# A change to a kernel

A Trainium2 kernel in raw Bass. Each change is traced through the code before it is run; then its result is given, and at the end why.

## The inputs

From the reference program:

~~~python
D_MODEL = 2048
BATCH = 1
SEQ = 256
DEPTH = 1
HEAD_DIM = 128
N_HEADS_DIFF = 6
N_HEADS_MOBA = 4
N_HEADS_DIL = 6
N_SELF_HEADS = N_HEADS_DIFF + N_HEADS_MOBA + N_HEADS_DIL
W_DIFF = N_HEADS_DIFF * HEAD_DIM
W_MOBA = N_HEADS_MOBA * HEAD_DIM
W_DIL = N_HEADS_DIL * HEAD_DIM
MIX_WIDTH = W_DIFF + W_MOBA + W_DIL
DIFF_QK_DIM = HEAD_DIM // 2
Q_BLOCK = 128
MOBA_BLOCK = 256
MOBA_TOPK = 3
MOBA_Q_CHUNK = 64
DIL_PAIRS = ((128, 1), (512, 4), (2048, 16))
DIL_BLOCK = 128
N_BUCKETS = 32
REL_MAX_DIST = 2048
N_MEM = 256
N_MEM_HEADS = 4
MEM_WIDTH = N_MEM_HEADS * HEAD_DIM
D_FF = 5632
CONV_WIDTH = 3
NORM_EPS = 1e-6
NEG_INF = -1e30
MIX_WIDTH_2 = D_MODEL
NSA_HEADS = 8
NSA_KV_HEADS = 2
HEAD_DIM_2 = MIX_WIDTH_2 // 2 // NSA_HEADS
NSA_WIDTH = NSA_HEADS * HEAD_DIM_2
GQA_GROUP = NSA_HEADS // NSA_KV_HEADS
KV_WIDTH = NSA_KV_HEADS * HEAD_DIM_2
ROPE_DIM = HEAD_DIM_2 // 4
ROPE_THETA = 500000.0
CMP_LEN = 32
CMP_STRIDE = 16
CMP_HIDDEN = 2 * HEAD_DIM_2
SEL_LEN = 64
def setup_inputs(seed=0):
    out = dict(first_inputs(seed))
    for name, value in second_inputs(seed + 1).items():
        if name != "x":
            out[name + "_2"] = value
    return out
def setup_inputs(seed=0):
    import zlib
    import numpy as np
    out = dict(_drawn_inputs(seed))
    spreads = {}
    factors = {'g_mix': 2.874,
     'diff_subln': 4.049,
     'g_cross': 8.0,
     'g_mem': 8.0,
     'g_ffn': 3.803,
     'conv_b': 8.0,
     'ff1_pre_g_2': 4.503,
     'ff1_post_g_2': 6.37,
     'mix_pre_g_2': 3.498,
     'mix_post_g_2': 13.6,
     'cmp_pos_k_2': 8.0,
     'nsa_gate_b_2': 50.085,
     'conv_b_2': 3.144,
     'rg_b_a_2': 54.164,
     'rg_b_i_2': 40.398,
     'attn_out_g_2': 27.918,
     'rec_out_g_2': 27.885,
     'ff2_pre_g_2': 22.925,
     'ff2_post_g_2': 37.391,
     'ple_pre_g_2': 34.612,
     'ple_post_g_2': 25.516,
     'cmp_pos_v_2': 6.571}
    for name, (base, spread) in spreads.items():
        noise = np.random.default_rng([zlib.crc32(name.encode()), seed]).standard_normal(out[name].shape)
        drawn = base * np.exp(spread * noise) if base else spread * noise
        out[name] = __import__('jax').numpy.asarray(drawn.astype(out[name].dtype))
    for name, factor in factors.items():
        out[name] = (out[name] * factor).astype(out[name].dtype)
    return out
~~~

## The kernel

This version passes the check below. Parts that the changes do not touch are left out, as marked.

~~~python
import math
from contextlib import ExitStack
import numpy as np
import concourse.bass as bass
from concourse import mybir
F32 = mybir.dt.float32
F32R = mybir.dt.float32r
I32 = mybir.dt.int32
ALU = mybir.AluOpType
ACT = mybir.ActivationFunctionType
AX_X = mybir.AxisListType.X
P = 128
# ... lines 13 to 16 left out
FC = FF // P
# ... lines 18 to 38 left out
PHASES = [("w_in", 5, 8), ("w_in_b", 7, 8), ("w_out", 4, 8), ("w_ckv", 2, 8), ("w_cq", 1, 8), ("w_co", 4, 2),
          ("up", 22, 8), ("down", 4, 22), ("ff1_up", 22, 8), ("ff1_down", 4, 22),
          ("in_c", 1, 8), ("nsa", 9, 0), ("wo_a", 4, 4), ("wo_r", 4, 4),
          ("ff2_up", 22, 8), ("ff2_down", 4, 22), ("ple_gate", 4, 8), ("ple_proj", 4, 1)]
PH = {}
_u = _c = 0
for _name, _cbs, _upc in PHASES:
    PH[_name] = dict(name=_name, u0=_u, c0=_c, cbs=_cbs, upc=_upc)
# ... lines 47 to 144 left out
def program(nc, a, out):
    with ExitStack() as ctx:
# ... lines 147 to 165 left out
        HR = sb("HR", "h", [P, FC, 2, T], F32R)
# ... lines 167 to 171 left out
        S = sb("S", "s", [P, 2688])
# ... lines 173 to 177 left out
        acc = ctx.enter_context(nc.psum_tensor("acc", [P, 8, 512], F32))
# ... lines 179 to 183 left out
        t1_full, acc_free = sem("t1_full"), sem("acc_free")
# ... lines 185 to 227 left out
        def bank_of(g):
            return 4 * ((g + 1) % 2) if g < PH["in_c"]["c0"] else 4 * (g % 2)
        def t1_count(g):
            return g + 1 - (0 if g < 5 else 11 if g < 76 else 28)
        def stat_bank(ph):
            return (bank_of(ph["c0"]) + 4) % 8 + 3
# ... lines 234 to 242 left out
        NORMS = ["mix", "mem", "cross", "ffn", "final", "ff1_pre", "ff1_post", "mix_pre",
                 "attn", "rec", "mix_post", "ff2_pre", "ff2_post", "ple_pre", "ple_post"]
# ... lines 245 to 249 left out
        SRC = {n: 4 * i for i, n in enumerate(["ffn", "final", "ff1_pre", "mix_pre", "ff2_pre",
# ... lines 251 to 270 left out
        maps_of = [[m for m, (pp, _) in enumerate(maps) if pp == p] for p in range(16)]
# ... lines 272 to 305 left out
        T1R = sb("T1R", "t1", [P, 4, T], F32R)
        T2R = sb("T2R", "t2", [P, 4, T], F32R)
        XCH = [(T1R if c < 4 else T2R)[:, c % 4, :] for c in range(8)]
        XCL = [HR[:, c // 2, c % 2, :] for c in XC_LO]
        XC = HFc[:, OF + 8:OF + 16, :]
        LA = HFc[:, ZX:ZX + 8, :]
        IX = HF[:, CBR + 1616:CBR + 3664].rearrange("p (c t) -> p c t", t=T)
        A_ = OPF[:, 0:2048].rearrange("p (c t) -> p c t", t=T)
        SPC = [8, 16, 24, 32, 48]
        NSUM = [16, 40]
        block = ctx.enter_context(nc.Block())
        @block.sync
        def _(sp):
            def load_x(g):
                sp.dma_start(X[:, 4 * g:4 * g + 4, :], a["x"].rearrange("(c p) t -> p c t", p=P)[:, 4 * g:4 * g + 4, :])\
                  .then_inc(x_in[g], 16)
            def load(u, more, src):
                if u >= SLOTS:
                    sp.wait_ge(lo_done, more + (u - SLOTS + 1))
                s = u % SLOTS
                w = src.shape[-1]
                sp.dma_start(raw[:, s, :].rearrange("p (k n) -> p k n", n=w), src).then_inc(raw_full[s], 16)
            def stream(name, col, weight, rows=256, width=NB):
                ph = PH[name]
                def block(c, i):
                    for u in range(ph["upc"]):
                        w, first = weight(c), col(c, i)
                        if name == "w_in" and c == 0 and u < 4:
                            load_x(u)
                        src = w[u * rows:(u + 1) * rows, bass.ds(first, width)]
                        load(ph["u0"] + c * ph["upc"] + u, i * (2 * ph["upc"]),
                             src.rearrange("(k p) n -> p k n", p=P))
                run_blocks(sp, ph, block, peel=1 if name == "w_in" else 0)
            def plain(w, first=0):
                return (lambda c, i: i * (2 * NB) + (c * NB + first)), (lambda c: w)
            def pairs(g, u, first_u=0):
                return ((lambda c, i: i * NB + ((c // 2) * NB + (first_u if c % 2 else 0))),
                        (lambda c: u if c % 2 else g))
            stream("w_in", *plain(a["w_in"]))
            for s in range(56):
                cb, r = LATE_COLS[s // 8], s % 8
                load(PH["w_in_b"]["u0"] + s, 0,
                     a["w_in"][256 * r:256 * r + 256, NB * cb:NB * cb + NB].rearrange("(k p) n -> p k n", p=P))
            for s, (c, r) in enumerate(OUT_UNITS):
                load(PH["w_out"]["u0"] + s, 0,
                     a["w_out"][256 * r:256 * r + 256, NB * c:NB * c + NB].rearrange("(k p) n -> p k n", p=P))
            stream("w_ckv", *plain(a["w_ckv"]))
            stream("w_cq", *plain(a["w_cq"]))
            stream("w_co", *plain(a["w_co"]))
            stream("up", *pairs(a["w_up"], a["w_up"], FF))
            stream("down", *plain(a["w_down"]))
            stream("ff1_up", *pairs(a["ff1_w_gate_2"], a["ff1_w_up_2"]))
            stream("ff1_down", *plain(a["ff1_w_down_2"]))
            stream("in_c", *plain(a["w_in_2"], 1024))
            for s, unit in enumerate(STAGE):
                if unit[0] == "w":
                    _, _, col, u = unit
                    src = a["w_in_2"][256 * u:256 * u + 256, col:col + NB].rearrange("(k p) n -> p k n", p=P)
                elif unit[0] == "c":
                    src = a[("cmp_k_w1_2", "cmp_v_w1_2")[unit[1]]][512 * unit[2]:512 * unit[2] + 512, :]\
                        .rearrange("(l p) n -> p l n", p=P)
                elif unit[0] == "g":
                    src = a["w_in_2"][1024 * unit[1]:1024 * unit[1] + 1024, 2560:2560 + P].rearrange("(k p) n -> p k n", p=P)
                else:
                    src = a[("rg_w_a_2", "rg_w_i_2")[unit[1]]].rearrange("h i j -> i h j")
                load(PH["nsa"]["u0"] + s, 0, src)
            for name, row in (("wo_a", 0), ("wo_r", 1024)):
                for n in range(16):
                    c, u = n // 4, n % 4
                    load(PH[name]["u0"] + n, 0,
                         a["w_out_2"][row + 256 * u:row + 256 * u + 256, NB * c:NB * c + NB]
                         .rearrange("(k p) n -> p k n", p=P))
            stream("ff2_up", *pairs(a["ff2_w_gate_2"], a["ff2_w_up_2"]))
            stream("ff2_down", *plain(a["ff2_w_down_2"]))
            stream("ple_gate", *plain(a["w_ple_gate_2"]))
            stream("ple_proj", *plain(a["w_ple_proj_2"]))
            for g in range(4):
                sp.wait_ge(out_done, g + 1)
                sp.dma_start(out.rearrange("(c p) t -> p c t", p=P)[:, 4 * g:4 * g + 4, :],
                             X[:, 4 * g:4 * g + 4, :]).then_inc(out_stored, 16)
            sp.wait_ge(out_stored, 16 * 4)
        @block.tensor
        def _(pe):
            def stat(name, src, bank=7):
                pe.wait_ge(colsum_ready, N[name] + 1)
                pe.wait_ge(ones_set, 1)
# ... lines 392 to 397 stand in the diff
                chunks = 1024 // width
                def block(c, i):
                    g = ph["c0"] + c
                    if g == 1:
                        pe.wait_ge(rt_sb, 1)
                    if g >= 2:
                        pe.wait_ge(acc_free, i * 2 + (g - 1))
                    b = bank_of(g)
                    for u in range(ph["upc"]):
                        n = ph["u0"] + c * ph["upc"] + u
                        s = n % SLOTS
                        ready(u)
                        pe.wait_ge(lo_done, i * (2 * ph["upc"]) + (n + 1))
                        for k in range(chunks):
                            x = opr(chunks * u + k)
                            last = u == ph["upc"] - 1 and k == chunks - 1
                            first = u == 0 and k == 0
                            for t in range(tiles):
                                col = k * width + t * P
                                if t % 2 == 0 or first:
                                    pe.matmul(acc[:, b + t, :], wh[:, s, col:col + P], x,
                                              start=first, stop=False)
                                mm = pe.matmul(acc[:, b + t, 0:T], wl[:, s, col:col + P], x[:, 0, :],
                                               start=False, stop=last and t % 2 == 0)
                                if t % 2 == 1 and not first:
                                    mm = pe.matmul(acc[:, b + t, :], wh[:, s, col:col + P], x,
                                                   start=False, stop=last)
                        mm.then_inc(units_used, 1)
                    if norm and isinstance(i, int) and c == 0:
                        stat(norm, colsum, bank=stat_bank(ph))
                    if after:
                        after(c)
                run_blocks(pe, ph, block, peel=2 if after else 1 if norm else 0)
            def from_op(first, per_unit=2):
                return (lambda k: OPR[:, k, :, :]), (lambda u: pe.wait_ge(xs_lo, first + per_unit * (u + 1)))
            pe.wait_ge(tab_loaded, 48)
            pe.matmul(acc[0:16, 2, :], HF[0:32, 0:16], HF[0:32, 512:1024], start=True, stop=True).then_inc(rt_ps, 1)
            gemm("w_in", *from_op(XS["mix"]), norm="mix")
            pe.wait_ge(cst_loaded, 16)
            def unit(n, g, ks, first, last):
                s = n % SLOTS
                pe.wait_ge(lo_done, n + 1)
                for k in range(2):
                    for t in range(4):
                        col = k * NB + t * P
                        dst, w_hi, w_lo = shared_tile(g, t), wh[:, s, col:col + P], wl[:, s, col:col + P]
                        pe.matmul(dst, w_hi, ks[k][:, 0, :], start=first and k == 0 and t % 2 == 0, stop=False,
                                  skip_group_check=True)
                        pe.matmul(dst, w_hi, ks[k][:, 1, :], start=False, stop=False, skip_group_check=True)
                        mm = pe.matmul(dst, w_lo, ks[k][:, 0, :], start=False, stop=last and k == 1,
                                       skip_group_check=True)
                mm.then_inc(units_used, 1)
            def scores(p):
                h = HEADS[p]
                pe.wait_ge(a_q, p + 1)
                if p == 6:
                    pe.wait_ge(d_var, 3)
                for m in maps_of[p]:
                    if m >= 2:
                        pe.wait_ge(a_sb, m if p >= 6 else m - 1)
                    lo, hi = (64 * maps[m][1], 64 * maps[m][1] + 64) if h < 6 else (0, P)
                    q, k, b = Qrev[p % 2], HFc[:, KC[h], :], score_bank(m)
                    pe.matmul(acc[:, b, 0:256], q[lo:hi, 0:P], k[lo:hi, :], start=True, stop=True)
                    pe.matmul(acc[:, b, 256:384], q[lo:hi, P:T], k[lo:hi, 0:P],
                              start=True, stop=True).then_inc(a_s, 1)
                if 1 <= p < 6:
                    pe.wait_ge(a_pt, p)
                if p >= 1:
                    pe.wait_ge(v_nat, p)
                for kt in range(2):
                    mm = pe.transpose(turned_v(p)[:, kt * P:(kt + 1) * P],
                                      HFc[:, VC[h], kt * P:(kt + 1) * P], ident[:, :])
                mm.then_inc(v_tp, 1)
            def turn(p):
                pe.wait_ge(a_pn, p + 1)
                if p >= 1:
                    pe.wait_ge(a_pt, p)
                if p < 6:
                    pe.wait_ge(v_nat, p + 1)
                pe.transpose(acc[:, 6, 0:P], Pn[:, 0:P], ident[:, :])
# ... lines 478 to 489 left out
                          start=False, stop=True).then_inc(a_o, 1)
            def attention(step):
                p = place_of(step, lambda p: LAG[p] + 1)
                if p is not None:
                    values(p)
                p = place_of(step, lambda p: LAG[p])
                if p is not None:
                    turn(p)
                p = place_of(step, lambda p: 0)
                if p is not None:
                    scores(p)
                if step in (28, 31, 34):
                    j = (step - 28) // 3
                    pe.wait_ge(d_sq, j + 1)
                    pe.matmul(acc[:, 4 + j, :], ones[:, :], HF[:, DSQ + 512 * j:DSQ + 512 * (j + 1)],
                              start=True, stop=True).then_inc(d_ps, 1)
            for s in range(56):
                g, u = PH["w_in_b"]["c0"] + s // 8, s % 8
                if u == 0:
                    pe.wait_ge(acc_free, g - 1)
                unit(PH["w_in_b"]["u0"] + s, g, [OPR[:, 2 * u + k, :, :] for k in range(2)], u == 0, u == 7)
                attention(s)
            for s, (c, r) in enumerate(OUT_UNITS):
                g = PH["w_out"]["c0"] + c
                first, last = s in (0, 6, 16, 24), s in (13, 15, 23, 31)
                if first:
                    pe.wait_ge(acc_free, g - 1)
                pe.wait_ge(xs_lo, XS["attn1"] + (13 if r in (3, 4) else 9 if r >= 5 else 3))
                unit(PH["w_out"]["u0"] + s, g, [HR[:, OUT_AT[2 * r + k], :, :] for k in range(2)], first, last)
                attention(56 + s)
                if s == 25:
                    stat("mem", colsum)
            gemm("w_ckv", lambda k: OPR[:, k, :, :], lambda u: pe.wait_ge(xs_lo, XS["mem"] + 16))
            gemm("w_cq", lambda k: HR[:, k, :, :], lambda u: pe.wait_ge(xs_lo, XS["cross"] + 2 * (u + 1)))
            pe.wait_ge(acc_free, PH["w_cq"]["c0"])
            stat("cross", colsum, bank=stat_bank(PH["w_cq"]))
            pe.wait_ge(proj_out, 8)
            for n in range(2):
                for j in range(4):
                    h, kt = (4 * n + j) // 2, j % 2
                    mm = pe.transpose(acc[:, 6 + n, j * P:(j + 1) * P],
                                      HFc[:, MKV + 4 + h, kt * P:(kt + 1) * P], ident[:, :])
                mm.then_inc(m_vtp, 1)
            mv = HF[:, MV:MV + 1024].rearrange("p (h t d) -> p h t d", h=4, t=2)
            Pm = [S[:, 0:512], S[:, 512:1024]]
            PTm = [S[:, 1024:1536], S[:, 1536:2048]]
            def m_scores(h):
                if h >= 2:
                    pe.wait_ge(m_p, h - 1)
                for t in range(2):
                    mm = pe.matmul(acc[:, h % 2, t * T:(t + 1) * T], HFc[:, MQ + h, t * P:(t + 1) * P],
                                   HFc[:, MKV + h, :], start=True, stop=True)
                mm.then_inc(m_s, 1)
            def m_turn(h):
                pe.wait_ge(m_pn, h + 1)
                if h >= 2:
                    pe.wait_ge(m_pt, h - 1)
                for kt in range(2):
                    for t in range(2):
                        mm = pe.transpose(acc[:, 2 + h % 2, kt * T + t * P:kt * T + (t + 1) * P],
                                          Pm[h % 2][:, t * T + kt * P:t * T + (kt + 1) * P], ident[:, :])
                mm.then_inc(m_tp, 1)
            def m_values(h):
                pe.wait_ge(m_pt, h + 1)
                if h >= 2:
                    pe.wait_ge(xs_lo, XS["catt"] + h - 1)
                for kt in range(2):
                    mm = pe.matmul(acc[:, 4 + h % 2, 0:T], mv[:, h, kt, :], PTm[h % 2][:, kt * T:(kt + 1) * T],
                                   start=(kt == 0), stop=(kt == 1))
                mm.then_inc(m_o, 1)
            pe.wait_ge(m_vnat, 2)
            m_scores(0)
            for h in range(4):
                if h + 1 < 4:
                    m_scores(h + 1)
                m_turn(h)
                m_values(h)
            pe.wait_ge(xs_lo, XS["catt"] + 4)
            gemm("w_co", *from_op(XS["catt"]))
            def from_hidden(f):
# ... lines 570 to 579 stand in the diff
            vcn = HF[0:NCMP, NC + 30:NC + 286].rearrange("p (g d) -> p g d", g=2)
            vsw = HF[:, NV:NV + 1024].rearrange("p (b g t d) -> p b g t d", b=2, g=2, t=2)
            swap = HF[0:32, OF * T:OF * T + 32]
            def gate_unit(n, g, u):
                s = n % SLOTS
                pe.wait_ge(lo_done, n + 1)
                for k in range(8):
                    x, first, last = OPR[:, 8 * u + k, :, :], u == 0 and k == 0, u == 1 and k == 7
                    w_hi, w_lo, dst = wh[:, s, k * P:(k + 1) * P], wl[:, s, k * P:(k + 1) * P], shared_tile(g, 0)
                    pe.matmul(dst, w_hi, x[:, 0, :], start=first, stop=False, skip_group_check=True)
                    pe.matmul(dst, w_hi, x[:, 1, :], start=False, stop=False, skip_group_check=True)
                    mm = pe.matmul(dst, w_lo, x[:, 0, :], start=False, stop=last, skip_group_check=True)
                mm.then_inc(units_used, 1)
            def cmp_unit(n, c, u):
                s = n % SLOTS
                if u == 0:
                    pe.wait_ge(cb_lo, 2 - c)
                pe.wait_ge(lo_done, n + 1)
                for k in range(4):
                    l = 4 * u + k
                    bh = CBRT[:, 2 * c, l * 30:l * 30 + P]
                    bl = CBRT[:, 2 * c + 1, l * 30:l * 30 + P]
                    w_h, w_l = wh[:, s, k * T:(k + 1) * T], wl[:, s, k * T:(k + 1) * T]
                    pe.matmul(acc[:, 4 + c, 0:T], bh, w_h, start=(l == 0), stop=False)
                    pe.matmul(acc[:, 4 + c, 0:T], bl, w_h, start=False, stop=False)
                    mm = pe.matmul(acc[:, 4 + c, 0:T], bh, w_l, start=False, stop=(l == 31))
                mm.then_inc(units_used, 1)
            def gate_pairs(n, r):
                s = n % SLOTS
                pe.wait_ge(xc_lo, 8)
                pe.wait_ge(lo_done, n + 1)
                for j in range(4):
                    q = 4 * r + j
                    if q == 0:
                        pe.wait_ge(acc_free, g0 + 8)
                        pe.wait_ge(rope_rd, 7)
                    if q >= 3:
                        pe.wait_ge(r_sig, q - 2)
                    for t in range(2):
                        h = 2 * j + t
                        dst = acc[:, RG_BANKS[q], t * T:(t + 1) * T]
                        w_hi, w_lo = wh[:, s, h * P:(h + 1) * P], wl[:, s, h * P:(h + 1) * P]
                        pe.matmul(dst, w_hi, XCH[h], start=(t == 0), stop=False, skip_group_check=True)
                        pe.matmul(dst, w_hi, XCL[h], start=False, stop=False, skip_group_check=True)
                        mm = pe.matmul(dst, w_lo, XCH[h], start=False, stop=True, skip_group_check=True)
                    if j < 3:
                        mm.then_inc(r_ps, 1)
                mm.then_inc(units_used, 1)
            def n_scores(h):
                g = h // 4
                if h == 0:
                    pe.wait_ge(c_kv, 1)
                    pe.wait_ge(v_nat, 18)
                pe.wait_ge(rope_done, 5 if h < 4 else 6 if h < 6 else 7)
                if h >= 1:
                    pe.wait_ge(n_pt, h)
                q = HFc[:, h, :]
                for br, kc in ((0, 12 + g), (1, 16 + g)):
                    pe.matmul(acc[:, 4 + br, 0:P], q[:, 0:P], HFc[:, kc, 0:P], start=True, stop=True)
                    pe.matmul(acc[:, 4 + br, P:3 * P], q[:, P:T], HFc[:, kc, :], start=True, stop=True)
                for t in range(2):
                    mm = pe.matmul(acc[:, 4, 384 + NCMP * t:384 + NCMP * (t + 1)], q[:, t * P:(t + 1) * P],
                                   kTc[:, NCMP * g:NCMP * (g + 1)], start=True, stop=True)
                mm.then_inc(n_s, 1)
            def n_turn(h):
                pn = nsa_p[h % 2]
                pe.wait_ge(n_pn, h + 1)
                for br in range(2):
                    o = 416 * br
                    pe.transpose(acc[:, 4 + br, 0:P], pn[:, o:o + P], ident[:, :])
                    pe.transpose(acc[:, 4 + br, P:2 * P], pn[:, o + P:o + 2 * P], ident[:, :])
                    pe.transpose(acc[:, 4 + br, 2 * P:3 * P], pn[:, o + 2 * P:o + 3 * P], ident[:, :])
                for t in range(2):
                    mm = pe.transpose(acc[0:NCMP, 4 + t, 3 * P:4 * P],
                                      pn[:, 384 + NCMP * t:384 + NCMP * (t + 1)], ident[:, :])
                mm.then_inc(n_tp, 1)
            ptt = HF[:, NPT:NPT + 768].rearrange("p (b n) -> p b n", b=2)
            ptc = HF[0:NCMP, NPT + 768:NPT + 1024]
            def n_values(h):
                g = h // 4
# ... lines 660 to 669 left out
            def rope(step):
                if step in TURNS_OF_ROPE:
# ... lines 672 to 675 left out
                    else:
                        pe.wait_ge(acc_free, g0 + (0, 1, 1, 2, 3, 4, 4)[j])
# ... lines 678 to 688 left out
            def turn_values(b):
                if b == 0:
                    pe.wait_ge(rope_rd, 4)
                else:
                    pe.wait_ge(v_nat, 17)
                    pe.wait_ge(acc_free, g0 + 3)
                for j in range(4):
                    g, kt = j // 2, j % 2
                    mm = pe.transpose(acc[:, 7, j * P:(j + 1) * P],
                                      HFc[:, 14 + 4 * b + g, kt * P:(kt + 1) * P], ident[:, :])
                mm.then_inc(v_tp, 1)
            def compressed(step):
                if step == 47:
                    pe.wait_ge(v_nat, 18)
                    pe.wait_ge(c_gelu, 2)
                    for c in range(2):
                        for j in range(2):
                            mm = pe.transpose(acc[:, 7, (2 * c + j) * 30:(2 * c + j + 1) * 30],
                                              CHID[c][:, j * P:(j + 1) * P], ident[0:30, 0:30])
                    mm.then_inc(c_tp, 1)
                if step == 48:
                    pe.wait_ge(c_tps, 1)
                    pe.wait_ge(w2_loaded, 32)
                    for j in range(2):
                        pe.matmul(acc[:, 7, 0:30], W2[0][:, j * P:(j + 1) * P], CHIDT[:, 0, j, :],
                                  start=(j == 0), stop=(j == 1))
                    for g in range(2):
                        for j in range(2):
                            mm = pe.matmul(acc[0:NCMP, 7, P + g * P:P + (g + 1) * P],
                                           CHIDT[:, 1, j, NCMP * g:NCMP * (g + 1)],
                                           W2[1][:, j * P:(j + 1) * P], start=(j == 0), stop=(j == 1))
                    mm.then_inc(c_out, 1)
            for s, item in enumerate(STAGE):
                n = n0 + s
                if item[0] == "w":
                    _, e, _, u = item
                    first, last = u == (4 if e == 8 else 0), u == (3 if e == 8 else 7)
                    if first:
                        pe.wait_ge(acc_free, g0 + e - 1)
                    unit(n, g0 + e, [OPR[:, 2 * u + k, :, :] for k in range(2)], first, last)
                elif item[0] == "c":
                    cmp_unit(n, item[1], item[2])
                elif item[0] == "g":
                    if item[1] == 0:
                        pe.wait_ge(acc_free, g0 + 3)
                    gate_unit(n, g0 + 4, item[1])
                else:
                    gate_pairs(n, item[1])
                rope(s)
                if s in (25, 38):
                    turn_values((25, 38).index(s))
                compressed(s)
                if s == 50:
                    pe.wait_ge(c_kv, 1)
                    pe.wait_ge(gt_sig, 1)
                    for t in range(2):
                        mm = pe.transpose(acc[:, 7, 24 * t:24 * t + 24], HFc[0:24, ZG, t * P:(t + 1) * P],
                                          ident[0:24, 0:24])
                    mm.then_inc(gt_tp, 1)
                if s - 4 in NSTART:
                    n_values(NSTART.index(s - 4))
                if s - 3 in NSTART:
                    n_turn(NSTART.index(s - 3))
                if s in NSTART:
                    n_scores(NSTART.index(s))
            for n in range(16):
                c, u = n // 4, n % 4
                if u == 0:
                    pe.wait_ge(acc_free, PH["wo_a"]["c0"] + c - 1)
                pe.wait_ge(xs_lo, XS["nsa"] + 2 * u + 2)
                unit(PH["wo_a"]["u0"] + n, PH["wo_a"]["c0"] + c, [OPR[:, 8 + 2 * u + k, :, :] for k in range(2)],
                     u == 0, u == 3)
                if n == 1:
                    stat("attn", colsum)
            for n in range(16):
                c, u = n // 4, n % 4
                if u == 0:
                    pe.wait_ge(acc_free, PH["wo_r"]["c0"] + c - 1)
                pe.wait_ge(xs_lo, XS["nsa"] + 8 + 2 * u + 2)
                unit(PH["wo_r"]["u0"] + n, PH["wo_r"]["c0"] + c, [OPR[:, 2 * u + k, :, :] for k in range(2)],
# ... lines 769 to 778 stand in the diff
        @block.scalar
        def _(act):
            act.dma_start(vec[:, :], a["vec"]).then_inc(vec_loaded, 16)
            act.dma_start(SM[0:24, 56:57], a["gate_b"]).then_inc(gb_loaded, 16)
            act.dma_start(ident[:, :], a["cst"][:, 0:P]).then_inc(cst_loaded, 16)
            act.dma_start(HF[0:32, 0:16], a["table"]).then_inc(tab_loaded, 16)
            act.dma_start(HF[0:32, 512:1024], a["onehot"]).then_inc(tab_loaded, 16)
            act.dma_start(HF[0:16, 1024:1536], a["diag"]).then_inc(tab_loaded, 16)
            act.dma_start(T2[:, 0, :], a["lam"].rearrange("a n -> (a n)").partition_broadcast(P))\
               .then_inc(lam_loaded, 16)
            def split(u, i, upc=0):
                s = u % SLOTS
                act.wait_ge(raw_full[s], i * (2 * upc * 16 // SLOTS) + 16 * (u // SLOTS + 1))
                if u >= SLOTS:
                    act.wait_ge(units_used, i * (2 * upc) + (u - SLOTS + 1))
                act.activation(wh[:, s, :], raw[:, s, :], ACT.Copy).then_inc(hi_done, 1)
            def splits(ph, c, i, first=0, end=None):
                for u in range(first, end or ph["upc"]):
                    n = ph["u0"] + c * ph["upc"] + u + LEAD
                    if n < UNITS:
                        split(n, i, ph["upc"])
            def take(ph, c, i, tiles=4, used=None):
                g = ph["c0"] + c
                if used is None:
                    act.wait_ge(units_used, i * (2 * ph["upc"]) + (ph["u0"] + (c + 1) * ph["upc"]))
                else:
                    act.wait_ge(units_used, used)
                if g >= 1:
                    act.wait_ge(acc_free, i * 2 + g)
                b = bank_of(g)
                act.activation(T1[:, 0:tiles, :], acc[:, b:b + tiles, T:2 * T], ACT.Copy).then_inc(t1_full, 1)
            def gemm(name, after=lambda c, i: None, tiles=4, norm=None):
                ph = PH[name]
                def block(c, i):
                    if norm and isinstance(i, int) and c == 0:
                        std(norm)
                    else:
                        splits(ph, c, i)
                    take(ph, c, i, tiles)
                    after(c, i)
                run_blocks(act, ph, block, peel=1 if norm else 0)
            def std(name, dst=RSTD, factor=1.0):
                act.wait_ge(inv_ready, N[name] + 1)
                act.activation(dst[:, :], S[:, 2304:2304 + T], ACT.Sqrt, scale=factor * factor)\
                   .then_inc(rstd_ready, 1)
            def prep(src, gain, dst, norm=None, ph=None, sq=None):
                for c in range(DC):
                    if ph and c >= 6 and c % 2 == 0:
                        split(ph["u0"] + LEAD + c // 2 - 3, 0)
                    if norm == "cross" and c % 4 == 0:
                        act.wait_ge(acc_free, PH["w_out"]["c0"] + c // 4 + 1)
                    elif norm and c % 4 == 0:
                        act.wait_ge(ssq_src, SRC[norm] + c // 4 + 1)
                    act.activation(dst(c), src(c), ACT.Copy, scale=v(gain, c)).then_inc(xs_hi, 1)
                if ph:
                    for u in range(DC // 2 - 3, ph["upc"]):
                        split(ph["u0"] + LEAD + u, 0)
                        if sq:
                            square(sq, u - (DC // 2 - 3))
                    if sq:
                        square(sq, 3)
            def square(name, g):
                if g == 3:
                    act.wait_ge(sq_added, 3 * PRE[name] + 2)
                act.activation(SQ_AT[g], X[:, 4 * g:4 * g + 4, :].rearrange("p c t -> p (c t)"), ACT.Square)\
                   .then_inc(sq_done, 1)
            act.wait_ge(vec_loaded, 16)
            for u in range(DC // 2):
                if u % 2 == 0:
                    act.wait_ge(x_in[u // 2], 16)
                for c in (2 * u, 2 * u + 1):
                    act.activation(OPR[:, c, 0, :], X[:, c, :], ACT.Copy, scale=v("g_mix", c)).then_inc(xs_hi, 1)
                split(u, 0)
            act.wait_ge(rt_sb, 1)
            act.dma_start(rtab_dram.ap(), HF[0:16, 1536:2048]).then_inc(rt_out, 16)
            for u in range(DC // 2, DC // 2 + LEAD):
                split(u, 0)
                square("mix", u - DC // 2)
            act.wait_ge(lam_sum, 1)
            act.activation(SM[:, LAMS + 2:LAMS + 4], SM[:, LAMS:LAMS + 2], ACT.Exp).then_inc(lam_exp, 1)
# ... lines 859 to 866 left out
            def q_rev(p):
# ... lines 868 to 870 left out
                elif p == 6:
                    act.wait_ge(acc_free, PH["w_in_b"]["c0"] + 5)
                elif p == 12:
                    act.wait_ge(acc_free, PH["w_in_b"]["c0"] + 7)
# ... lines 875 to 893 left out
            def o_hi(p):
# ... lines 895 to 899 left out
                else:
                    act.activation(HR[:, OUT_AT[h], 0, :], src, ACT.Copy).then_inc(xs_hi, 1)
            def attention(step):
# ... lines 903 to 917 left out
                for j in range(3):
# ... lines 919 to 922 left out
                    if step == 32 + 3 * j:
                        act.wait_ge(d_mix, j + 1)
                        act.activation(HR[:, 2 * j:2 * j + 2, 0, :], sq.rearrange("p (c t) -> p c t", t=T), ACT.Copy)\
# ... lines 926 to 944 left out
            prep(lambda c: X[:, c, :], "g_cross", lambda c: HR[:, c, 0, :], "cross", PH["w_ckv"], "cross")
# ... lines 946 to 971 left out
            def ff_up(name, f, conv, norm):
                ph = PH[name]
                def pair(j, i):
# ... lines 975 to 997 left out
                    act.activation(HR[:, bass.ds(i * 4 + 4 * j, 4), 0, :], T2[:, :, :], ACT.Copy).then_inc(hid_hi, 1)
# ... lines 999 to 1003 left out
            std("final")
            prep(lambda c: X[:, c, :], "ff1_pre_g_2", lambda c: OPR[:, c, 0, :], "ff1_pre", PH["ff1_up"], "ff1_pre")
            ff_up("ff1_up", 1, False, "ff1_pre")
            gemm("ff1_down")
            std("ff1_post", factor=0.5)
            prep(lambda c: X[:, c, :], "mix_pre_g_2", lambda c: OPR[:, c, 0, :], "mix_pre", PH["in_c"], "mix_pre")
# ... lines 1010 to 1012 left out
            gemm("in_c", norm="mix_pre")
            n0, g0 = PH["nsa"]["u0"], PH["nsa"]["c0"]
# ... lines 1015 to 1051 left out
            for s in range(84):
# ... lines 1053 to 1075 left out
                if s == 49:
                    act.wait_ge(gb_loaded, 16)
                    act.wait_ge(acc_free, g0 + 5)
# ... lines 1079 to 1086 left out
                if s in CONV0:
                    act.wait_ge(acc_free, g0 + (6 if s < 60 else 7))
# ... lines 1089 to 1134 left out
            std("mix_post")
            prep(lambda c: X[:, c, :], "ff2_pre_g_2", lambda c: OPR[:, c, 0, :], "ff2_pre", PH["ff2_up"], "ff2_pre")
            ff_up("ff2_up", 2, False, "ff2_pre")
            gemm("ff2_down")
            std("ff2_post", factor=0.5)
            prep(lambda c: X[:, c, :], "ple_pre_g_2", lambda c: OPR[:, c, 0, :], "ple_pre", PH["ple_gate"], "ple_pre")
# ... lines 1141 to 1143 left out
            act.activation(HR[:, 8:10, 0, :], HF[:, 12288:12800].rearrange("p (c t) -> p c t", t=T),
# ... lines 1145 to 1149 left out
            gemm("ple_gate", gate_after, norm="ple_pre")
# ... lines 1151 to 1153 left out
        def _(dve):
# ... lines 1155 to 1167 left out
            def collect(ph, c, i, dst, tiles=4):
                g = ph["c0"] + c
                dve.wait_ge(t1_full, i * 2 + t1_count(g))
                b = bank_of(g)
                dve.tensor_tensor(dst, acc[:, b:b + tiles, 0:T], T1[:, 0:tiles, :], ALU.add).then_inc(acc_free, 1)
            def collected(ph, c, i):
                dve.wait_ge(acc_free, i * 2 + (ph["c0"] + c + 1))
            def gemm(name, evac, norm=None):
                ph = PH[name]
                def block(c, i):
                    if norm and isinstance(i, int) and c == 0:
                        fold(norm)
                        rstd(norm, bank=stat_bank(ph))
# ... lines 1181 to 1216 left out
            def rstd(name, width=D, bank=7, wait=True):
# ... lines 1218 to 1220 left out
                dve.tensor_scalar(var, acc[:, bank, 0:T], 1.0 / width, EPS, ALU.mult, ALU.add).then_inc(var_ready, 1)
# ... lines 1222 to 1326 left out
            def o_lo(p):
                if p >= 6:
                    at = OUT_AT[HEADS[p]]
                    dve.wait_ge(xs_hi, XS["attn1"] + 3 + p - 5)
                    dve.tensor_tensor(HR[:, at, 1, :], acc[:, 7, 0:T][:, ::-1],
                                      HR[:, at, 0, :].bitcast(F32), ALU.subtract).then_inc(xs_lo, 1)
            def sub_norm(step):
                for j in range(3):
# ... lines 1335 to 1347 left out
                    if step == 33 + 3 * j:
                        dve.wait_ge(xs_hi, XS["attn1"] + j + 1)
                        dve.tensor_tensor(HR[:, 2 * j:2 * j + 2, 1, :], sq.rearrange("p (c t) -> p c t", t=T),
                                          HR[:, 2 * j:2 * j + 2, 0, :].bitcast(F32), ALU.subtract).then_inc(xs_lo, 1)
            def evac_in(e):
                g, cb = PH["w_in_b"]["c0"] + e, LATE_COLS[e]
                dve.wait_ge(units_used, PH["w_in_b"]["u0"] + 8 * e + 8)
                dve.tensor_tensor(HFc[:, 4 * cb:4 * cb + 4, :], shared_tiles(g), bc(RSTD[:, :], 4), ALU.mult)\
                   .then_inc(acc_free, 1)
            def evac_out(c, s):
                dve.wait_ge(units_used, PH["w_out"]["u0"] + s + 1)
                x = X[:, 4 * c:4 * c + 4, :]
                dve.tensor_tensor(x, shared_tiles(PH["w_out"]["c0"] + c), x, ALU.add).then_inc(acc_free, 1)
# ... lines 1361 to 1390 left out
            prep(XS["cross"], lambda c: X[:, c, :], "g_cross", HR, PH["w_ckv"], sq="cross")
# ... lines 1392 to 1397 left out
            rstd("cross", bank=stat_bank(PH["w_cq"]))
# ... lines 1399 to 1426 left out
            def ff_up(name, f, conv, norm):
                ph = PH[name]
                def pair(j, i):
                    n = 11 * f + j + 1
                    if j == 0:
                        fold(norm)
                        rstd(norm, bank=stat_bank(ph))
# ... lines 1434 to 1459 left out
                    dve.tensor_tensor(HR[:, bass.ds(i * 4 + 4 * j, 4), 1, :], T2[:, :, :],
                                      HR[:, bass.ds(i * 4 + 4 * j, 4), 0, :].bitcast(F32), ALU.subtract)\
# ... lines 1462 to 1469 left out
            gemm("down", residual("final"))
            dve.wait_ge(ssq_src, SRC["final"] + 4)
            fold("final", X[:, 12:16, :])
            rstd("final")
# ... lines 1474 to 1481 left out
            prep_x(XS["ff1"], "ff1_pre_g_2", PH["ff1_up"], "ff1_pre", final_scale)
            ff_up("ff1_up", 1, False, "ff1_pre")
            gemm("ff1_down", to_y(Y, 0))
            dve.wait_ge(acc_free, PH["in_c"]["c0"])
            fold("ff1_post", Y[:, 12:16, :])
            rstd("ff1_post")
            prep_x(XS["mixp"], "mix_pre_g_2", PH["in_c"], "mix_pre",
                   post_norm(Y, 0, "ff1_post_g_2", ssq_src, SRC["mix_pre"]))
            gemm("in_c", scaled(8, RSTD, 8), norm="mix_pre")
            n0, g0 = PH["nsa"]["u0"], PH["nsa"]["c0"]
# ... lines 1492 to 1530 left out
            def rotate(j, chunk, bank):
# ... lines 1532 to 1536 left out
                dve.tensor_tensor(part, acc[0:32, bank, :].rearrange("p (c t) -> p c t", t=T),
# ... lines 1538 to 1599 left out
            def evac_stage(e, step):
# ... lines 1601 to 1603 left out
                dve.tensor_tensor(HFc[:, c:c + n, :], src, bc(RSTD[:, :], n), ALU.mult).then_inc(acc_free, 1)
# ... lines 1605 to 1691 left out
            for n in range(16):
                if n % 4 == 3:
# ... lines 1694 to 1696 left out
                    dve.tensor_tensor(HFc[:, 4 * c:4 * c + 4, :], shared_tiles(ph["c0"] + c), bc(RSTD[:, :], 4),
                                      ALU.mult).then_inc(acc_free, 1)
# ... lines 1699 to 1715 left out
            for n in range(16):
                if n % 4 == 3:
# ... lines 1718 to 1720 left out
                    dve.tensor_tensor(T2[:, :, :], shared_tiles(ph["c0"] + c), bc(RSTDM[:, :], 4), ALU.mult)\
                       .then_inc(acc_free, 1)
                    dve.wait_ge(acc_free, ph["c0"] + c + 1)
# ... lines 1724 to 1731 left out
            dve.wait_ge(acc_free, PH["ff2_up"]["c0"])
            fold("mix_post", HFc[:, 12:16, :])
            rstd("mix_post")
            prep_x(XS["ff2"], "ff2_pre_g_2", PH["ff2_up"], "ff2_pre",
                   post_norm(HFc, 0, "mix_post_g_2", ssq_src, SRC["ff2_pre"]))
            ff_up("ff2_up", 2, False, "ff2_pre")
            gemm("ff2_down", to_y(Y, 0))
            dve.wait_ge(acc_free, PH["ple_gate"]["c0"])
            fold("ff2_post", Y[:, 12:16, :])
            rstd("ff2_post")
            prep_x(XS["ple"], "ple_pre_g_2", PH["ple_gate"], "ple_pre",
                   post_norm(Y, 0, "ff2_post_g_2", ssq_src, SRC["ple_pre"]))
            dve.wait_ge(xs_hi, XS["p"] + 1)
            dve.tensor_tensor(HR[:, 8:10, 1, :], HF[:, 12288:12800].rearrange("p (c t) -> p c t", t=T),
                              HR[:, 8:10, 0, :].bitcast(F32), ALU.subtract).then_inc(xs_lo, 1)
            gemm("ple_gate", scaled(0, RSTD, 0, done=pg_pre), norm="ple_pre")
# ... lines 1748 to 1762 left out
        def _(gp):
# ... lines 1764 to 1786 left out
            squares("final", four(X, n=3), ssq_src, SRC["final"] + 1)
            squares("ff1_post", four(Y, n=3), acc_free, PH["ff1_down"]["c0"] + 1)
            squares("attn", four(HFc, OF, 1), n_of, 8, 0)
            squares("rec", four(HFc, OF + 8, 1), r_h, 1, 0)
            squares("mix_post", four(HFc, n=3), wo_done, 1)
            squares("ff2_post", four(Y, n=3), acc_free, PH["ff2_down"]["c0"] + 1)
# ... lines 1793 to 1797 left out
def kernel(**inputs):
# ... lines 1799 to 1811 left out
    arrays["vec"] = _np.ascontiguousarray(_np.concatenate(
        [_np.asarray(inputs[name]).reshape(-1, P) for name, _ in VECS], axis=0).T)
# ... lines 1814 to 1820 left out
~~~

## The check

Each version is built for the chip and then run in the instruction-level simulator with its race detector on. The run must end, and the outputs must be finite and agree with the reference within bounds. A version can fail by a data race, a semaphore race, a deadlock, NaN or inf, wrong values, a read of memory that it has not written, or a refusal by the build. The simulator fills memory that was never written with NaN and refuses most reads of bytes that still belong to an earlier tile. The race detector takes semaphore waits and drains, with what follows from them, as order. Queue order serves between TensorE's matmuls and transposes, except in the row-tile case below; on another engine it does not order a compute instruction's write after an earlier compute instruction's read, whatever the distance. It also counts as data races, when nothing orders them, two engines on one PSUM bank and 32-partition quadrant, reads included; two matmuls from different row tiles of one tiling mode into one bank and quadrant; and two Pool instructions in which different Q7 cores both read or both write the same 16 partitions, the cores being counted from each operand's start partition. A wait on an engine's compute instruction covers its earlier compute instructions. Most reads of SBUF or PSUM bytes last written under another tensor's name are refused, padding included.

## Change 1, to the kernel above

~~~diff
--- before.py
+++ after.py
@@ -392,6 +392,14 @@
                 pe.matmul(acc[:, bank, 0:T], ones[:, :], src, start=True, stop=True).then_inc(stat_ready, 1)
                 pe.wait_ge(var_ready, N[name] + 1)
             colsum = S[:, 1024:1280]
+            def keep_busy(n, x, bank):
+                for _ in range(n):
+                    pe.matmul(acc[:, bank, :], x[:, 0, 0:P], x, start=True, stop=True)
+            def seam(name, x, following):
+                pe.wait_ge(acc_free, PH[following]["c0"] - 1)
+                keep_busy(20, x, bank_of(PH[following]["c0"]))
+                stat(name, colsum)
+                keep_busy(28, x, bank_of(PH[following]["c0"]))
             def gemm(name, opr, ready, tiles=4, norm=None, after=None):
                 ph = PH[name]
                 width = 1024 // (8 if tiles == 1 else 2)
@@ -570,10 +578,10 @@
                 return (lambda k: HR[:, k, :, :]), (lambda u: pe.wait_ge(hid_lo, 11 * f + u // 2 + 1))
             gemm("up", *from_op(XS["ffn"]), norm="ffn")
             gemm("down", *from_hidden(0))
-            stat("final", colsum)
+            seam("final", HR[:, 0, :, :], "ff1_up")
             gemm("ff1_up", *from_op(XS["ff1"]), norm="ff1_pre")
             gemm("ff1_down", *from_hidden(1))
-            stat("ff1_post", colsum)
+            seam("ff1_post", HR[:, 0, :, :], "in_c")
             gemm("in_c", *from_op(XS["mixp"]), norm="mix_pre")
             n0, g0 = PH["nsa"]["u0"], PH["nsa"]["c0"]
             kTc = HF[:, NC:NC + 30]
@@ -769,10 +777,10 @@
                      u == 0, u == 3)
                 if n == 1:
                     stat("rec", colsum)
-            stat("mix_post", colsum)
+            seam("mix_post", T1R[:, 0:2, :], "ff2_up")
             gemm("ff2_up", *from_op(XS["ff2"]), norm="ff2_pre")
             gemm("ff2_down", *from_hidden(2))
-            stat("ff2_post", colsum)
+            seam("ff2_post", HR[:, 0, :, :], "ple_gate")
             gemm("ple_gate", *from_op(XS["ple"]), norm="ple_pre")
             gemm("ple_proj", lambda k: HR[:, 8 + k, :, :], lambda u: pe.wait_ge(xs_lo, XS["p"] + 1))
             stat("ple_post", colsum)
~~~

### Trace

1. The diff, hunk by hunk.
 - Hunk 1 adds `keep_busy(n, x, bank)`, which is n matmuls into `acc[:, bank, :]` with `x[:, 0, 0:P]` stationary and `x` moving. It also adds `seam`, which waits on `acc_free`, runs 20 matmuls, then `stat(name, colsum)` in bank 7, then 28 matmuls.
 - Hunk 2 replaces the stats "final" and "ff1_post" by seams on `HR[:, 0, :, :]`, followed by "ff1_up" and "in_c".
 - Hunk 3 does the same for "mix_post" (`T1R[:, 0:2, :]`, following "ff2_up") and "ff2_post" (`HR[:, 0, :, :]`, following "ple_gate").
 No semaphore is added and no increment is added.

2. Column-block starts, summed from `PHASES`: w_in 0, w_in_b 5, w_out 12, w_ckv 16, w_cq 18, w_co 19, up 23, down 45, ff1_up 49, ff1_down 71, in_c 75, nsa 76, wo_a 85, wo_r 89, ff2_up 93, ff2_down 115, ple_gate 119, ple_proj 123. The thresholds 5 and 76 in `t1_count` agree with the starts of w_in_b and nsa.

3. Operand legality of `keep_busy`. `HR[:, 0, :, :]` is [128, 2, 256] in float32r, so 512 columns stream into `acc[:, bank, :]`, which is 512 fp32 or 2 KiB. The Trainium skill's PSUM page limits one matmul output to one bank, and this fills exactly one. The stationary `x[:, 0, 0:P]` is [128, 128] of the same dtype. `start=True, stop=True` overwrites on every trip, so 20 or 28 trips accumulate nothing. The shapes are legal.

4. Seam "final". `pe.wait_ge(acc_free, PH[following]["c0"] - 1)` waits for 48. `bank_of(49)` is 4 * (50 % 2) = 0. The last block of "down" is g = 48, with `bank_of(48)` = 4 * (49 % 2) = 4, so banks 4 to 7. The block before it, g = 47, is in banks 0 to 3. Question: can bank 0 still be read? The vector engine's `collect` for g = 47 makes `acc_free` 48, and it ran after `t1_full` reported the scalar engine's read of the same banks. Both readers of bank 0 are therefore finished. The 20 matmuls touch bank 0 only, while g = 48 is evacuated from 4 to 7. `stat` writes bank 7 only after `colsum_ready`, as before. Closed.

5. `HR` chunk 0 during that seam. The "down" phase used it as hidden data under the name HR, and the next printed writer is `act.activation(HR[:, bass.ds(i * 4 + 4 * j, 4), 0, :], ...)` in `ff_up` of ff1. That hidden result comes from ff1_up's matmuls, which follow the 28 busy matmuls on the tensor queue. The tensor engine page says matmuls complete in program order, so a wait on the later units covers the busy reads. The wait lines inside `ff_up` are left out.

6. Seam "ff1_post", following "in_c". The wait is for 75 - 1 = 74. For the target, g = 75 is not below `PH["in_c"]["c0"]`, so the second form of `bank_of` applies: 4 * (75 % 2) = 4. For ff1_down the first form applies: g = 71 gives 0, 72 gives 4, 73 gives 0, 74 gives 4 * (75 % 2) = 4. The alternation breaks at exactly this boundary: g = 74 and g = 75 share banks 4 to 7.

7. What `acc_free` >= 74 proves. `collect` of block g raises the count to g + 1, so 74 is reached when g = 73 has been collected, out of banks 0 to 3. Block 74 needs 75. At count 74 its evacuation is still open: the scalar `take` reads `acc[:, 4:8, T:2 * T]` and the vector `collect` reads `acc[:, 4:8, 0:T]`. Does another wait stand between them and the 20 matmuls? In `seam`, `keep_busy(20, ...)` comes before `stat`, so none in the seam does. The last wait in the gemm itself, before block 74's matmuls, is `acc_free` >= 73.

8. Why the old order held. The removed `stat("ff1_post", colsum)` began with `pe.wait_ge(colsum_ready, ...)`. On the vector queue, `dve.wait_ge(acc_free, PH["in_c"]["c0"])`, that is 75, precedes `fold("ff1_post", Y[:, 12:16, :])`. The stat was thus held until block 74 had been collected, and `gemm("in_c")`'s own wait for 74 was covered by it. The 20 matmuls now run ahead of that protection.

9. The consequence on the machine. Tensor queue: block 74's last matmul, a wait already met or soon met by block 73, then `acc[:, 4, :]` overwritten with `start=True`. Scalar queue: `take` waits for block 74's `units_used`, then reads bank 4, columns 256 to 511. Vector queue: it waits for `t1_full`, then reads bank 4, columns 0 to 255. Nothing orders those reads against the busy writes. All 128 partitions are shared, so even the bank rule alone is broken; the PSUM page calls two engines on one bank and quadrant a collision. The values of tile 0 in block 74 would also be replaced, but the unordered pair is there whatever the timing.

10. Seam "mix_post". The wait is for 92 and `bank_of(93)` = 4. The body of `shared_tile` is left out, so the banks of blocks 91 and 92 cannot be read directly; g = 93 itself used this bank behind the same count, though additionally behind the stat. `T1R` was filled under that name for `XCH`. `t1_count` jumps from 11 to 28, which is 17 blocks (nsa 9 and wo 8) without a `take`, so no `take` writes T1 there. Whether the left-out body of `post_norm` or the buffers in `SQ_AT` use T1 is not shown, so this part stays open.

11. Seam "ff2_post". The wait is for 118 and `bank_of(119)` = 4 * (119 % 2) = 4. Block 118 is in bank 0 and block 117 in bank 4, already collected at count 118. Both lie in the second form of `bank_of`, so the alternation is intact. The scalar and vector writes to `HR[:, 8:10, ...]` miss chunk 0. Closed.

12. Weighing. Three seams use the half of PSUM opposite to the block being evacuated, or appear to, with "mix_post" partly unseen. The "ff1_post" seam does not: the parity of `bank_of` flips at in_c, and the wait for 74 leaves block 74's readers in bank 4 unordered with the 20 matmuls. That holds on every schedule and comes before the open question at "mix_post". The forecast is a data race on PSUM bank 4, tensor writes against scalar and vector reads.

Verdict before the run: it fails with a data race (chance of passing: 4 in 100).

### Result

The version failed with a data race.

~~~text
PsumBankConflict: PSUM bank conflict (core 0): Activation READ(acc) and the earlier PE WRITE(acc) both use PSUM bank 4, partitions 0-31, and nothing orders them: the earlier instruction is PE instruction #11985 and engine Activation is only synchronized with PE instructions through #11966.
Prior Instruction I-9255 :  PE Matmult out=[dt.float32@acc_set+2048:[[4096, 128], [1, 512]]] in=[dt.float32r@HR_55_set:[[22528, 128], [1, 512]], dt.float32r@HR_55_set:[[22528, 128], [1, 128]]] start_tensor_calc=True stop_tensor_calc=True tile_size=(128, 128) tile_position=(0, 0) 
Current Instruction I-16631 : ACT Activation wait:S[acc_free]>=R[Activation_tmp_16628] out=[dt.float32@T1_58_set:[[1024, 128], [1, 1024]]] in=[dt.float32@acc_set+2304:[[4096, 128], [512, 4], [1, 256]], 0, 1, 0] func=ActivationFunctionType.Copy  update:S[t1_full]++1
~~~

## Trying a fix

Steps 6 and 7 found it. PE #11985 writes offset 2048, bank 4; Activation reads from 2304, banks 4 to 7, and is synchronized only through #11966. The repair places the busy matmuls opposite block 74, in the banks that `acc_free` >= 74 has released.

~~~diff
--- before.py
+++ after.py
@@ -398,7 +398,7 @@
             def seam(name, x, following):
                 pe.wait_ge(acc_free, PH[following]["c0"] - 1)
-                keep_busy(20, x, bank_of(PH[following]["c0"]))
+                keep_busy(20, x, (bank_of(PH[following]["c0"] - 1) + 4) % 8)
                 stat(name, colsum)
-                keep_busy(28, x, bank_of(PH[following]["c0"]))
+                keep_busy(28, x, (bank_of(PH[following]["c0"] - 1) + 4) % 8)
             def gemm(name, opr, ready, tiles=4, norm=None, after=None):
                 ph = PH[name]
~~~

The new expression gives bank 0 for "ff1_post", whose block 73 was collected at count 74; the other seams keep banks 0, 4 and 4. The stat still holds in_c until count 75, and its next stat uses bank 3. No count or space changes. The remaining risk is hidden uses of T1 and HR during the 28 matmuls, above all at "mix_post", where left-out lines may write T1. A pass is more likely than not. Chance of passing: 75 in 100.

The patched version passed the check.

The run confirms that `(bank_of(PH[following]["c0"] - 1) + 4) % 8` cures the fault; the patched version was not run on a chip. All 20 and 28 busy matmuls stay and no wait is added, so nothing is given up. Only the seam before `in_c` changes bank, from 4 to 0. The forecast's claim that the stat holds `in_c` until 75 rests in part on the left-out body of `fold`.

## Why change 1 failed

A count on `acc_free` shows that the blocks it has counted have been read out; a bank of theirs is free only if no later block has been placed in it. With a wait for all but the last block before the seam, the target must lie outside that last block's banks, or the matmuls must wait until that block is collected too. The bank of the next block is not enough to go by. The two forms of `bank_of` give 74 and 75 the same half. Before the change, `dve.wait_ge(acc_free, PH["in_c"]["c0"])` ahead of the fold held back the tensor engine's stat. The Trainium skill's PSUM page says that a collision on one bank and quadrant raises an error and gives wrong reads; on a chip the result could go wrong that way, and block 74's sums in bank 4 could be overwritten before they are read (not run).

The trace in hindsight. The forecast before the first run was right, and steps 6 and 7 decided it. The starts 49, 75, 93 and 119 and the seam waits 48, 74, 92 and 118 hold on a recount. One detail of step 7 is loose: in the gemm, `ready(u)` and `pe.wait_ge(lo_done, ...)` come after the wait for `acc_free` >= 73, so that wait is only the last one on `acc_free`; the others guard operands and do not order block 74's evacuation. Step 8 rested on the left-out body of `fold` for the link to `colsum_ready`. Step 10 left `shared_tile` and the uses of T1 open. The patched version keeps `T1R` and bank 4 at that seam and passes, so the check found no fault there. The same goes for step 5's left-out waits in `ff_up`, HR chunk 0 being unchanged.

To carry over. When matmuls are added at a phase seam ahead of the wait that used to guard it, compute the bank of the last block not yet evacuated as well as that of the next block, especially where the bank formula changes parity.
